# A change to a kernel

A Trainium2 kernel in Tile. Each change is traced through the code before it is run; then its result is given, and at the end why.

## The inputs

From the reference program:

~~~python
D_MODEL = 2048
BATCH = 1
SEQ = 512
DEPTH = 1
DEC_BATCH = 8
DEC_SEQ = 1
PAST_LEN = 2048
PAGE_SIZE = 128
N_META = 16
HG_WIDTH = D_MODEL // 2
AT_WIDTH = D_MODEL - HG_WIDTH
HG_DK = 128
HG_DV = 128
HG_HEADS = HG_WIDTH // HG_DV
HG_KW = HG_HEADS * HG_DK
AT_DQK = 64
AT_DV = 2 * AT_DQK
AT_HEADS = AT_WIDTH // AT_DV
AT_QKW = AT_HEADS * 2 * AT_DQK
N_BUCKETS = 32
MAX_DISTANCE = 128
MAX_EXACT = N_BUCKETS // 2
CHUNK = 64
Q_BLOCK = 128
RMS_EPS = 1e-6
NEG_INF = -1e30
PROJ_WIDTHS = [HG_KW, HG_KW, HG_WIDTH, HG_WIDTH, AT_QKW, AT_QKW, AT_WIDTH, AT_WIDTH]
D_IN = sum(PROJ_WIDTHS)
SPLIT_OFFSETS = [int(v) for v in np.cumsum(PROJ_WIDTHS)[:-1]]
kernel_name = "hymba_hgrn2_diffattn_decode_step"
_drawn_inputs = setup_inputs
def setup_inputs(seed: int = 0) -> dict:
    key = jax.random.key(seed)
    ks = jax.random.split(key, 16)
    n_pages = PAST_LEN // PAGE_SIZE
    n_phys = (5 * DEC_BATCH * n_pages + 3) // 4
    perm = jax.random.permutation(ks[5], n_phys)[:DEC_BATCH * n_pages]
    page_table = perm.reshape(DEC_BATCH, n_pages).astype(jnp.int32)
    f32 = jnp.float32
    return {
        "x_prompt": jax.random.normal(ks[0], (BATCH, SEQ, D_MODEL), f32),
        "x_sample": jax.random.normal(ks[1], (DEC_BATCH, DEC_SEQ, D_MODEL), f32),
        "cache_k": jax.random.normal(ks[2], (DEPTH, n_phys, PAGE_SIZE, AT_HEADS, 2 * AT_DQK), f32),
        "cache_v": jax.random.normal(ks[3], (DEPTH, n_phys, PAGE_SIZE, AT_HEADS, AT_DV), f32),
        "state_hgrn": 0.3 * jax.random.normal(ks[4], (DEPTH, DEC_BATCH, HG_HEADS, HG_DK, HG_DV), f32),
        "page_table": page_table,
        "meta_tokens": jax.random.normal(ks[6], (N_META, D_MODEL), f32),
        "rel_bias": 0.1 * jax.random.normal(ks[7], (N_BUCKETS, AT_HEADS), f32),
        "hgrn_lb": 0.1 * jax.random.normal(ks[8], (DEPTH + 1, HG_KW), f32),
        "norm_g": 1.0 + 0.02 * jax.random.normal(ks[9], (DEPTH, D_MODEL), f32),
        "w_in": jax.random.normal(ks[10], (DEPTH, D_MODEL, D_IN), f32) * D_MODEL ** -0.5,
        "hgrn_norm_g": 1.0 + 0.02 * jax.random.normal(ks[11], (DEPTH, HG_DV), f32),
        "diff_norm_g": 1.0 + 0.02 * jax.random.normal(ks[12], (DEPTH, AT_DV), f32),
        "diff_lambda": 0.1 * jax.random.normal(ks[13], (DEPTH, 4, AT_DQK), f32),
        "w_out": jax.random.normal(ks[14], (DEPTH, D_MODEL, D_MODEL), f32) * D_MODEL ** -0.5,
        "final_norm_g": 1.0 + 0.02 * jax.random.normal(ks[15], (D_MODEL,), f32),
    }
def setup_inputs(seed=0):
    import zlib
    import numpy as np
    out = dict(_drawn_inputs(seed))
    spreads = {}
    factors = {'rel_bias': 2.863,
     'hgrn_norm_g': 6.319,
     'diff_norm_g': 8.0,
     'diff_lambda': 8.0,
     'final_norm_g': 2.722}
    for name, (base, spread) in spreads.items():
        noise = np.random.default_rng([zlib.crc32(name.encode()), seed]).standard_normal(out[name].shape)
        drawn = base * np.exp(spread * noise) if base else spread * noise
        out[name] = __import__('jax').numpy.asarray(drawn.astype(out[name].dtype))
    for name, factor in factors.items():
        out[name] = (out[name] * factor).astype(out[name].dtype)
    return out
~~~

## The kernel

This version passes the check below. Parts that the changes do not touch are left out, as marked.

~~~python
import math
from contextlib import ExitStack
import numpy as np
import concourse.bass as bass
import concourse.tile as tile
from concourse import mybir
from concourse._compat import with_exitstack
F32 = mybir.dt.float32
F32R = mybir.dt.float32r
U32 = mybir.dt.uint32
I32 = mybir.dt.int32
AF = mybir.ActivationFunctionType
ALU = mybir.AluOpType
AX = mybir.AxisListType
P = 128
D = 2048
KC = D // P
SEQ = 512
NS = 8
NM = 16
CK = NM + SEQ + NS
CQ = SEQ + NS
S0 = SEQ
K0 = NM + SEQ
NKEY = NM + SEQ
H = 8
NPG = 16
NPHYS = 160
CHUNK = 64
EPS = 1e-6
NEG = -1e30
LAM_INIT = 0.8 - 0.6 * math.exp(-0.3 * 0)
W = 656
def rel_bucket(n):
    n = np.maximum(n, 0)
    nl = np.maximum(n, 16).astype(np.float32)
    large = 16 + (np.log(nl / np.float32(16)) / np.float32(math.log(128 / 16)) * np.float32(16)).astype(np.int32)
    return np.where(n < 16, n, np.minimum(large, 31))
def shape_constants():
    ident = np.eye(P, dtype=np.float32)
# ... lines 41 to 56 left out
OF = W
NOH = W + 3 * P
class Clock:
    LATENCY = 0.15
    def __init__(self):
        self.now = dict.fromkeys(("pe", "dve", "act", "pool", "dma"), 0.0)
        self.written, self.read = {}, {}
        self.rings = {}
    def __getitem__(self, e):
        return self.now[e]
    def tile(self, t, tag, bufs):
        ring = self.rings.setdefault(tag, [])
        name = t.tensor.name
        if len(ring) == bufs:
            old = ring.pop(0)
            self.read[name] = max(self.read.get(old, (0.0, ""))[0], self.written.get(old, (0.0, ""))[0]), ""
        ring.append(name)
        return t
    def issue(self, e, cost, outs, ins):
        start = self.now[e]
        for table, aps in ((self.written, ins + outs), (self.read, outs)):
            for ap in aps:
                t, by = table.get(ap.tensor.name, (0.0, e))
                if by != e:
                    start = max(start, t + self.LATENCY)
        self.now[e] = end = start + cost
        for ap in ins:
            n = ap.tensor.name
            self.read[n] = max(self.read.get(n, (0.0, "")), (end, e))
        for ap in outs:
            self.written[ap.tensor.name] = end, e
    def arrive(self, ap, mb):
        start = max(self.now["dma"], self.now["pe"], self.now["dve"])
        self.now["dma"] = start + mb * 3.0
        self.written[ap.tensor.name] = self.now["dma"] + 2.0, "dma"
class Counted:
    def __init__(self, eng, clock, name):
        self.eng, self.clock, self.name = eng, clock, name
    def __getattr__(self, op):
        f = getattr(self.eng, op)
        def call(*a, **k):
            r = f(*a, **k)
            aps = [x for x in a if hasattr(x, "free_size")]
            outs = [x for x in (k.get("out"), k.get("accum_out")) if x is not None]
            if "out" not in k:
                outs.append(aps.pop(0))
            ins = aps + [x for n, x in k.items() if hasattr(x, "free_size") and n not in ("out", "accum_out")]
            n = (ins[0] if op == "tensor_reduce" else outs[-1] if "out" not in k else outs[0]).free_size()
            if self.name == "pe":
                t = 0.11 if op == "transpose" else n / 2400 + 0.004 if ap_dtype(ins[0]) == F32R else 0.2 if n == 1 else max(0.11, n / 600)
            elif self.name == "dve":
                t = 0.065 + n / 960 + (0.06 if op in ("scalar_tensor_tensor", "tensor_tensor_reduce") else 0)
            elif self.name == "act":
                t = 0.07 + n / 1200
            else:
                t = n / 410
            self.clock.issue(self.name, t, outs, ins)
            return r
        return call
def ap_dtype(ap):
    return ap.dtype
@with_exitstack
def layer_kernel(ctx: ExitStack, tc: tile.TileContext, A):
    nc = tc.nc
    PSUM = bass.MemoryType.PSUM
    cp = ctx.enter_context(tc.tile_pool(name="const", bufs=1))
    big = ctx.enter_context(tc.tile_pool(name="big", bufs=1))
    wp = ctx.enter_context(tc.tile_pool(name="wp", bufs=2))
    mp = ctx.enter_context(tc.tile_pool(name="mp", bufs=1))
    sm = ctx.enter_context(tc.tile_pool(name="sm", bufs=2))
    psd = ctx.enter_context(tc.tile_pool(name="psd", bufs=3, space=PSUM))
    pst = ctx.enter_context(tc.tile_pool(name="pst", bufs=2, space=PSUM))
    pss = ctx.enter_context(tc.tile_pool(name="pss", bufs=2, space=PSUM))
    psv = ctx.enter_context(tc.tile_pool(name="psv", bufs=1, space=PSUM))
    dr = ctx.enter_context(tc.tile_pool(name="dr", bufs=1, space=bass.MemoryType.DRAM))
    clock = Clock()
    V, G, T = Counted(nc.vector, clock, "dve"), Counted(nc.gpsimd, clock, "pool"), Counted(nc.tensor, clock, "pe")
    load, store = nc.sync.dma_start, nc.scalar.dma_start
    EXPLN = "natural_log_exp_and_others"
    table = [None]
    def expln():
        if table[0] != EXPLN:
            nc.scalar.preload_act_table_set(EXPLN)
            table[0] = EXPLN
            clock.now["act"] += 1.3
    class Act(Counted):
        def activation(self, out, in_, func, **k):
            if func in (AF.Exp, AF.Ln):
                expln()
            elif func in (AF.Silu, AF.Sigmoid):
                if table[0] != func:
                    clock.now["act"] += 1.3
                table[0] = func
            return Counted.__getattr__(self, "activation")(out, in_, func, **k)
    S = Act(nc.scalar, clock, "act")
    expln()
    def tp(name):
        return clock.tile(pst.tile([P, 512], F32, name=name, tag="tp"), "tp", 2)
    def sc(name):
        return clock.tile(pss.tile([P, 512], F32, name=name, tag="sc"), "sc", 2)
    pre = ctx.enter_context(ExitStack())
    hw = pre.enter_context(tc.tile_pool(name="pre", bufs=1))
    ident = cp.tile([P, P], F32, name="ident")
    load(out=ident, in_=A["cst"][:, 0:P])
    xn = [P, P, P, P, NM + NS]
    xs = [None] * 5
    def load_x(j):
        xs[j] = hw.tile([P, D], F32, name=f"x{j}", tag=f"L{j % 4}")
        load(out=xs[j], in_=A["x_prompt"][0, j * P:(j + 1) * P, :])
    grow = hw.tile([1, D], F32, name="grow", tag="grow")
    store(out=grow, in_=A["norm_g"])
    rowg = hw.tile([KC, P], F32, name="rowg", tag="rowg")
    store(out=rowg, in_=A["norm_g"][0].rearrange("(k p) -> k p", p=P))
    xs4 = hw.tile([NM + NS, D], F32, name="x4", tag="L3")
    xs[4] = xs4
    load(out=xs4[0:NM, :], in_=A["meta_tokens"])
    load(out=xs4[NM:NM + NS, :], in_=A["x_sample"][:, 0, :])
    load_x(0)
    load_x(1)
    ones = cp.tile([P, P], F32, name="ones")
    G.memset(ones, 1.0)
    eps = cp.tile([P, 1], F32, name="eps")
    G.memset(eps, EPS)
    gB = hw.tile([P, D], F32, name="gB", tag="gB")
    warm = psv.tile([P, 512], F32, name="warm", tag="pv")
    def keep_warm(n):
        for _ in range(n):
            T.matmul(warm[:, :P], ones, ones, start=True, stop=True)
    GK = 4
    NPB = 6
    NG = KC // GK
    LEAD = 3
    def win(o):
        return A["w_in"][0, :, o * P:(o + 1) * P]
    HQ, HF, HI, HG, AQ, AK, AV, AG = (8 * i for i in range(8))
    blocks = []
    MID = NM + SEQ // 2
# ... lines 194 to 208 left out
    NIN = len(blocks)
    LASTP = ((0, 256), (256, CQ))
    for n in range(KC):
        blocks.append((f"o{n}", A["w_out"][0, :, n * P:(n + 1) * P], ((0, 256), (256, CQ)) if n < KC - 1 else LASTP))
    NB = len(blocks)
    raws, parts, psums = {}, {}, {}
    def load_raw(i):
        b, z = divmod(i, 2)
        if b < NB:
            raws[i] = wp.tile([P, KC // 2, P], F32, name="raw", tag="raw", bufs=3)
            clock.arrive(raws[i], 0.5)
            (store if i > 2 else load)(out=raws[i], in_=blocks[b][1][z * D // 2:(z + 1) * D // 2, :].rearrange("(k p) n -> p k n", p=P))
    def split(u):
        if u >= NB * NG:
            return
        b, g = divmod(u, NG)
        i, z = divmod(u, NG // 2)
        raw = raws[i][:, z * GK:(z + 1) * GK, :]
        hi = clock.tile(wp.tile([P, GK, P], F32R, name="hi", tag="hi", bufs=4), "hi", 4)
        lo = clock.tile(wp.tile([P, GK, P], F32R, name="lo", tag="lo", bufs=4), "lo", 4)
        S.copy(hi, raw)
        (V if lo_on_dve(b, g) else G).tensor_tensor(lo, raw, hi.bitcast(F32), op=ALU.subtract)
        parts[u] = (hi, lo)
        if z == 0 and i:
            load_raw(i + 2)
    def lo_on_dve(b, g):
        return True
    def group(u, mh, ml, only=None):
        b, g = divmod(u, NG)
        halves = blocks[b][2]
        keep = only is not None and only < len(halves) - 1
        if b not in psums:
            psums[b] = [clock.tile(psd.tile([P, c1 - c0], F32, name="ps", tag="ps"), "ps", 3) for c0, c1 in halves]
        hi, lo = parts[u] if keep else parts.pop(u)
        for z, ((c0, c1), ps) in enumerate(zip(halves, psums[b])):
            if only not in (None, z):
                continue
            for kk in range(GK):
                k = g * GK + kk
                T.matmul(ps, hi[:, kk, :], mh[g][:, kk, c0:c1], start=k == 0, stop=False)
                T.matmul(ps, hi[:, kk, :], ml[g][:, kk, c0:c1], start=False, stop=False)
            for kk in range(GK):
                k = g * GK + kk
                T.matmul(ps, lo[:, kk, :], mh[g][:, kk, c0:c1], start=False, stop=k == KC - 1)
    load_raw(0)
    xh = [big.tile([P, GK, CK], F32R, name=f"xh{g}", tag=f"xh{g}") for g in range(NG)]
    xl = [big.tile([P, GK, CK], F32R, name=f"xl{g}", tag=f"xl{g}") for g in range(NG)]
    junk = mp.tile([P, D], mybir.dt.bfloat16, name="junk", tag="aq")
    turn = [0]
    stats = {}
    def norm_stat(j):
        n = xn[j]
        ss = stats[j] = sm.tile([P, 1], F32, name="ss", bufs=5)
        S.activation(junk[:n], xs[j][:n], AF.Square, accum_out=ss[:n])
        S.activation(ss[:n], ss[:n], AF.Ln, scale=1.0 / D, bias=eps[:n])
        S.activation(ss[:n], ss[:n], AF.Exp, scale=-0.5)
    def norm_scale(j, q):
        cs = slice(q * 512, (q + 1) * 512)
        V.scalar_tensor_tensor(xs[j][:, cs], xs[j][:, cs], stats[j], gB[:, cs], op0=ALU.mult, op1=ALU.mult)
    def to_columns(j, g):
        turn[0] += 1
        t = (tp if turn[0] % 2 else sc)("t_x")
        for kk in range(GK):
            T.transpose(t[:, kk * P:(kk + 1) * P], xs[j][:, (g * GK + kk) * P:(g * GK + kk + 1) * P], ident)
        t3 = t.rearrange("p (k c) -> p k c", c=P)
        cs = slice(NM + j * P, NM + (j + 1) * P)
        S.copy(xh[g][:, :, cs], t3)
        V.tensor_tensor(xl[g][:, :, cs], t3, xh[g][:, :, cs].bitcast(F32), op=ALU.subtract)
# ... lines 277 to 287 left out
    tg = psd.tile([P, 512], F32, name="t_gx", tag="ps")
    T.transpose(tg[:, 0:KC], rowg, ident[:KC, :KC])
    gx = hw.tile([P, KC], F32, name="gx", tag="gx")
# ... lines 291 to 293 left out
    t = psd.tile([P, 512], F32, name="t_xs", tag="ps")
# ... lines 295 to 306 left out
    x24 = hw.tile([P, KC, 24], F32, name="x24", tag="x24")
    V.tensor_tensor(x24, t[:, :KC * 24].rearrange("p (k c) -> p k c", c=24), gx.unsqueeze(2).to_broadcast([P, KC, 24]), op=ALU.mult)
    def small_columns(g):
        for c0, c1, s0, s1 in ((0, NM, 0, NM), (K0, CK, NM, NM + NS)):
            xv = x24[:, g * GK:(g + 1) * GK, s0:s1]
            G.tensor_copy(xh[g][:, :, c0:c1], xv)
            G.tensor_tensor(xl[g][:, :, c0:c1], xv, xh[g][:, :, c0:c1].bitcast(F32), op=ALU.subtract)
# ... lines 314 to 358 left out
    rows = hw.tile([18, P], F32, name="rows", tag="rows")
    load(out=rows[0:16, :], in_=A["hgrn_lb"].rearrange("r (h p) -> (r h) p", p=P))
    load(out=rows[16:17, :], in_=A["hgrn_norm_g"])
    load(out=rows[17:18, :], in_=A["diff_norm_g"])
    oh = hw.tile([33, NOH], F32, name="oh", tag="oh")
    load(out=oh, in_=A["oh"])
    relb = hw.tile([33, H], F32, name="relb", tag="relb")
    V.memset(relb[32:33, :], NEG)
    load(out=relb[0:32, :], in_=A["rel_bias"])
    dl = hw.tile([P, 256], F32, name="dl", tag="dl")
    load(out=dl, in_=A["diff_lambda"].rearrange("a b c -> a (b c)").to_broadcast([P, 256]))
    ptab = cp.tile([1, P], I32, name="ptab")
    load(out=ptab, in_=A["page_table"].rearrange("(o s) p -> o (s p)", o=1))
    cst = cp.tile([P, P + CK], F32, name="cst")
    load(out=cst, in_=A["cst"][:, P:])
    pairm = cst[:, 0:P].bitcast(U32)
    scanm = cst[:, P:P + CK]
    dp = hw.tile([P, 2, 64], F32, name="dp", tag="dp")
    dlv = dl.rearrange("p (a b c) -> p a b c", a=2, b=2)
    nlam = cp.tile([P, 1], F32, name="nlam")
    lb = cp.tile([P, H], F32, name="lb")
    lb1 = cp.tile([P, H], F32, name="lb1")
    bm = cp.tile([P, 3, H], F32, name="bm")
    bdec = cp.tile([P, NPG, 2 * H], F32, name="bdec")
    b_far, b_near, b_new = bm[:, 0, :], bm[:, 1, :], bm[:, 2, :]
    rowd = dr.tile([H, W], F32, name="rowd")
    skew = dr.tile([H, P * W], F32, name="skew")
    gat = cp.tile([P, 1], F32, name="gat")
    cols = cp.tile([P, 18], F32, name="cols")
    ghg = cols[:, 16:17]
    def small_constants():
# ... lines 390 to 394 left out
        dsum = sm.tile([P, 2], F32, name="dsum", bufs=1)
        V.tensor_reduce(dsum, dp, axis=AX.X, op=ALU.add)
        lbm = sm.tile([P, H], F32, name="lbm", bufs=1)
        lbe = sm.tile([P, 2, H], F32, name="lbe", bufs=1)
        lbr = cols[:, 0:16].rearrange("p (r h) -> p r h", r=2)
        V.tensor_tensor(lbm, lbr[:, 0, :], lbr[:, 1, :], op=ALU.max)
        V.tensor_tensor(lbe, lbr, lbm.unsqueeze(1).to_broadcast([P, 2, H]), op=ALU.subtract)
# ... lines 402 to 404 left out
        brow = hw.tile([H, W], F32, name="brow", tag="brow")
# ... lines 406 to 432 left out
    aq = mp.tile([P, H, CQ], F32, name="aq")
    ak = [None] * H
    hgm = [None] * H
    akS = cp.tile([P, NS, H], F32, name="akS")
    avS = cp.tile([P, NS, H], F32, name="avS")
    oSa = cp.tile([P, NS, H], F32, name="oSa")
    oSh = cp.tile([P, H, NS], F32, name="oSh")
    wnew = cp.tile([P, NS, H], F32, name="wnew")
    snew = cp.tile([P, NS, H, 2], F32, name="snew")
    gSh = cp.tile([P, H, NS], F32, name="gSh")
    gSa = cp.tile([P, H, NS], F32, name="gSa")
    amask = [cp.tile([P, P], F32, name=f"am{i}") for i in range(2)]
    ktail = [cp.tile([P, 2 * NM], F32, name=f"kt{i}") for i in range(2)]
    for a in amask + ktail:
        G.memset(a, 0.0)
    slot = [0]
    flags = {}
    threads = []
    pages = []
    def flag(name):
        flags[name] = slot[0]
    def spawn(gen, *after, first=False):
        threads.insert(0 if first else len(threads), [gen, list(after), 0])
    def step_threads():
        ran = False
        for th in list(threads):
            if th[2] > slot[0] or any(flags.get(f, slot[0]) >= slot[0] for f in th[1]):
                continue
            ran = True
            try:
                w = next(th[0])
                th[2] = slot[0] + (w if isinstance(w, int) else 1)
                th[1] = [] if w is None or isinstance(w, int) else [w] if isinstance(w, str) else list(w)
            except StopIteration:
                threads.remove(th)
        return ran
    LATE, SOON = (3.0, 1.5, 4.0, 4.0), 0.0
    def fill():
        ph = 0 if "av0" not in flags else 1 if "attn7" not in flags else 2 if "hgrn7" not in flags else 3
        while clock["dve"] < clock["pe"] + LATE[ph]:
            i = done[0]
            if i < len(loaded) and clock.written[loaded[i].tensor.name][0] > clock["pe"] + SOON:
                break
            if not page_step():
                break
    def later(slots, **k):
        def gen():
            yield slots
            store(**k)
        spawn(gen())
    qd = dr.tile([NS, H * P], F32, name="qd")
    hvd = [dr.tile([NS, P], F32, name=f"hvd{h}") for h in range(H)]
    ck = A["cache_k"][0].rearrange("g t h d -> g t (h d)")
    cv = A["cache_v"][0].rearrange("g t h d -> g t (h d)")
    scs, qbs, ws, accs = {}, {}, {}, {}
    AHEAD = NPB - 1
    KA = 3
    steps = [("k", s, g) for s in range(KA) for g in range(NPG)]
    for s in range(NS):
        ks = [("k", s + KA, g) for g in range(NPG)] if s + KA < NS else []
        vs = [("v", s, g) for g in range(NPG)]
        if s:
            steps += ks[:2] + [x for i in range(NPG) for x in vs[i:i + 1] + ks[i + 2:i + 3]]
        else:
            steps += vs[:2] + [x for i in range(NPG) for x in ks[i:i + 1] + vs[i + 2:i + 3]]
    loaded = []
    done = [0]
    def load_pages(upto):
        while len(loaded) < min(upto, len(steps)):
            kind, s, g = steps[len(loaded)]
            i = s * NPG + g
            t = pg.tile([P, H * P], F32, name="pgt", tag="pg", bufs=NPB)
            r = nc.sync.value_load(ptab[0:1, i:i + 1], min_val=0, max_val=NPHYS - 1)
            load(out=t, in_=(ck if kind == "k" else cv)[bass.ds(r, 1), :, :].rearrange("o t c -> (o t) c"))
            loaded.append(t)
            clock.arrive(t, 0.5)
    half = [0]
    def load_q(s):
        if s < NS:
            qbs[s] = pg.tile([P, H * P], F32, name="qb", tag="acc" if s == 1 else "qb")
            clock.arrive(qbs[s], 0.5)
            load(out=qbs[s], in_=qd[s:s + 1, :].to_broadcast([P, H * P]))
    def page_step():
        i = done[0]
        if i >= len(steps):
            return False
        kind, s, g = steps[i]
        z = half[0]
        if z == 0:
            if kind == "k" and (flags.get("q", slot[0]) >= slot[0] or g == 0 and s >= KA and f"w{s - KA}" not in flags):
                return False
            if kind == "v" and (f"w{s}" not in flags or g == 0 and s and flags.get(f"pv{s - 1}", slot[0]) >= slot[0]):
                return False
            load_pages(i + 1)
            if g == 0 and kind == "k":
                scs[s] = sm.tile([P, NPG + 1, 2 * H], F32, name="scd", bufs=KA)
            elif g == 0:
                accs[s] = pg.tile([P, H, P], F32, name="acc", tag="acc")
        pt = loaded[i]
        if kind == "k":
            if z == 0:
                V.tensor_tensor(pt, pt, qbs[s], op=ALU.mult)
            else:
                V.tensor_reduce(scs[s][:, g, :], pt.rearrange("p (a d) -> p a d", d=64), axis=AX.X, op=ALU.add)
        else:
            acc, w = accs[s], ws[s]
            vt = pt.rearrange("p (h d) -> p h d", d=P)
            for h in range(z * H // 2, (z + 1) * H // 2):
                if g == 0:
                    V.tensor_scalar(acc[:, h, :], vt[:, h, :], w[:, g, h:h + 1], None, op0=ALU.mult)
                else:
                    V.scalar_tensor_tensor(acc[:, h, :], vt[:, h, :], w[:, g, h:h + 1], acc[:, h, :], op0=ALU.mult, op1=ALU.add)
        half[0] = 1 - z
        if z:
            if g == NPG - 1:
                if kind == "k":
                    if s != 1:
                        load_q(s + 1 if s else 2)
                    spawn(softmax_dec(s), "snew", *([f"w{s - 1}"] if s else []))
                else:
                    spawn(pv_end(s))
            done[0] += 1
            load_pages(i + 1 + AHEAD)
        return True
    def softmax_dec(s):
        sco = scs[s]
        scp = sco[:, 0:NPG, :]
        V.tensor_tensor(scp, scp, bdec, op=ALU.add)
        V.tensor_copy(sco[:, NPG, :], snew[:, s].rearrange("p h c -> p (h c)"))
        mx = sm.tile([P, 2 * H], F32, name="mx", bufs=1)
        V.tensor_reduce(mx, sco.rearrange("p g a -> p a g"), axis=AX.X, op=ALU.max)
        yield 2
        t = tp("t_mx")
        T.transpose(t[:2 * H, :P], mx, ident)
        m16 = sm.tile([2 * H, 1], F32, name="m16", bufs=1)
        V.tensor_reduce(m16, t[:2 * H, :P], axis=AX.X, op=ALU.max)
        yield 2
        t2 = tp("t_mb")
        T.matmul(t2[:, :2 * H], m16.to_broadcast([2 * H, P]), ident[:2 * H, :2 * H], start=True, stop=True)
        V.tensor_tensor(sco, sco, t2[:, :2 * H].unsqueeze(1).to_broadcast([P, NPG + 1, 2 * H]), op=ALU.subtract)
        yield
        S.activation(sco, sco, AF.Exp)
        yield
        rs = sm.tile([P, 2 * H], F32, name="rs", bufs=1)
        V.tensor_reduce(rs, scp.rearrange("p g a -> p a g"), axis=AX.X, op=ALU.add)
        yield 2
        t3 = tp("t_sum")
        T.matmul(t3[:, :2 * H], ones, rs, start=True, stop=True)
        cf = sm.tile([P, 2 * H], F32, name="cf", bufs=1)
        V.tensor_tensor(cf, t3[:, :2 * H], sco[:, NPG, :], op=ALU.add)
        V.reciprocal(cf, cf)
        c1 = cf.rearrange("p (h c) -> p h c", c=2)[:, :, 1]
        V.tensor_scalar(c1, c1, nlam, None, op0=ALU.mult)
        V.tensor_tensor(sco, sco, cf.unsqueeze(1).to_broadcast([P, NPG + 1, 2 * H]), op=ALU.mult)
        w = sm.tile([P, NPG, H], F32, name="wd", bufs=KA)
        scv = sco.rearrange("p g (h c) -> p g h c", c=2)
        V.tensor_tensor(w, scv[:, 0:NPG, :, 0], scv[:, 0:NPG, :, 1], op=ALU.add)
        V.tensor_tensor(wnew[:, s, :], scv[:, NPG, :, 0], scv[:, NPG, :, 1], op=ALU.add)
        ws[s] = w
        flag(f"w{s}")
    def pv_end(s):
        yield
        t = tp("t_o")
        for h in range(H):
            T.matmul(t[:, h:h + 1], accs[s][:, h, :], ones[:, 0:1], start=True, stop=True)
        S.copy(oSa[:, s, :], t[:, 0:H])
        flag(f"pv{s}")
    def decode_q():
        for b in range(2):
            qs = hw.tile([NS, 512], F32, name="qs", tag="t3", bufs=2)
            t = tp("t_q")
            for h in range(4):
                T.transpose(t[:NS, h * P:(h + 1) * P], aq[:, b * 4 + h, S0:S0 + NS], ident)
            S.activation(qs, t[:NS, :], AF.Copy, scale=-1.0)
            store(out=qd[:, b * 512:(b + 1) * 512], in_=qs)
        load_q(0)
        load_q(1)
        load_pages(AHEAD)
        flag("q")
        yield
    def decode_snew():
        pr = sm.tile([P, NS, H], F32, name="pr", bufs=1)
        G.tensor_tensor(pr, aq[:, :, S0:S0 + NS].rearrange("p h s -> p s h"), akS, op=ALU.mult)
        yield
        for c in range(2):
            cs = slice(c * 64, (c + 1) * 64)
            t = tp("t_sn")
            T.matmul(t[:, :NS * H], ones[cs, :], pr[cs].rearrange("p s h -> p (s h)"), start=True, stop=True)
            V.tensor_tensor(snew[:, :, :, c], b_new.unsqueeze(1).to_broadcast([P, NS, H]),
                            t[:, :NS * H].rearrange("p (s h) -> p s h", h=H), op=ALU.subtract)
        flag("snew")
        yield
    def to_tok(src, h, name, tag, dst, dst_s):
# ... lines 626 to 630 left out
        tok = hw.tile([P, 5, P], F32, name=name, tag=tag, bufs=2)
# ... lines 632 to 637 left out
    def k_out(h):
        to_tok(ak[h], h, "ktok", "t5", A["k_prompt"], A["k_sample"])
        yield
    def norm_chain(o, n, g, name, sq=None):
        if sq is None:
            sq = hw.tile([P, 512], F32, name="sq", tag="t6")[:, :n]
        S.activation(sq, o, AF.Square)
        yield
        t = tp("t_" + name)
        T.matmul(t[:, :n], ones, sq, start=True, stop=True)
        S.activation(sq, t[:, :n], AF.Ln, scale=1.0 / P, bias=eps)
        S.activation(sq, sq, AF.Exp, scale=-0.5)
        yield
        fill()
        V.scalar_tensor_tensor(o, o, g, sq, op0=ALU.mult, op1=ALU.mult)
    avs = {}
    def attn_head(h):
        av = avs[h]
        strip = hw.tile([P, 528], F32, name="strip", tag="t1", bufs=2)
        flat = skew[h]
        clock.arrive(strip, 0.25)
        load(out=strip, in_=bass.AP(tensor=flat.tensor, offset=flat.offset, ap=[[W - 1, P], [1, 528]]))
# ... lines 660 to 664 left out
        heads[h] = dict(h=h, strip=strip, vtok=vtok, nm=sm.tile([P, 3, 4], F32, name="nm"),
                        s1=sm.tile([P, 4, 2], F32, name="s1"))
# ... lines 667 to 669 left out
    def attn():
        live = {}
        for n in range(4 * H + 4):
# ... lines 673 to 678 left out
            if i4:
                a, jj = i4["head"], i4["j"]
                o = psv.tile([P, 512], F32, name="o", tag="pv")
# ... lines 682 to 689 left out
            if i3:
# ... lines 691 to 697 left out
                i3["wT"] = hw.tile([P, 512], F32, name="wT", tag="t4", bufs=2)
                S.copy(i3["wT"][:, :L2], t[:, :L2])
                i3["wmT"] = sm.tile([NM, P], F32, name="wmT")
# ... lines 701 to 706 left out
            if n < 4 * H:
                L = (j + 1) * P + NM
# ... lines 709 to 719 left out
            if i2:
# ... lines 721 to 723 left out
                r = sm.tile([P, 2], F32, name="r")
# ... lines 725 to 730 left out
            if n < 4 * H:
                a = head
                x0 = 384 - j * P
                for c in range(2):
                    p = hw.tile([P, NKEY], F32, name=f"p{c}", tag=f"t{2 + c}", bufs=3 - c)
# ... lines 736 to 745 left out
    def tl(n, tag, bufs):
        return hw.tile([P, CK], F32, name=n, tag=tag, bufs=bufs)
    def hgrn(h):
        f = fts[h]
        kx, b = tl("hk", "t1", 2), tl("hb", "t1", 2)
        S.activation(f, f, AF.Identity, scale=lb1[:, h:h + 1], bias=lb[:, h:h + 1])
        S.activation(kx, f, AF.Identity, scale=-1.0, bias=1.0)
        S.activation(f, f, AF.Ln)
        yield
        V.tensor_tensor_scan(b, scanm, f, 0.0, op0=ALU.mult, op1=ALU.add)
# ... lines 756 to 771 left out
        vt = tp("t_hvt")
        for j in range(4):
            T.transpose(vt[:, j * P:(j + 1) * P], v[:, NM + j * P:NM + (j + 1) * P], ident)
        hv8 = sm.tile([NS, P], F32, name="hv8", bufs=1)
        S.copy(hv8, t[:NS, 0:P])
        store(out=hvd[h], in_=hv8)
        vkm = sm.tile([NM, 2, P], F32, name="vkm", bufs=1)
        S.copy(vkm[:, 0, :], t[:NM, P:2 * P])
        vtok = hw.tile([P, 4, P], F32, name="hvtok", tag="t5", bufs=2)
        S.copy(vtok.rearrange("p j d -> p (j d)"), vt)
        yield
        sd = pg.tile([P, NS, P], F32, name="sd", tag="pg", bufs=NPB)
        clock.arrive(sd, 0.5)
        load(out=sd, in_=A["state_hgrn"][0, :, h].rearrange("s k v -> k s v"))
        vb = pg.tile([P, NS, P], F32, name="vb", tag="pg", bufs=NPB)
        clock.arrive(vb, 0.5)
        load(out=vb, in_=hvd[h].rearrange("(o s) d -> o s d", o=1).to_broadcast([P, NS, P]))
        kt = tp("t_hkt")
        for j in range(4):
# ... lines 791 to 794 left out
        ktok = hw.tile([P, 4, P], F32, name="hktok", tag="t4", bufs=2)
# ... lines 796 to 799 left out
        st = sm.tile([P, P], F32, name="st", tag="st", bufs=5)
# ... lines 801 to 803 left out
        o = mp.tile([P, CQ], F32, name="hgm", tag=f"ak{h}")
# ... lines 805 to 807 left out
        for j in range(5):
            if prev:
                am, s0, s1, jj = prev
                op = psv.tile([P, 512], F32, name="ho", tag="pv")
# ... lines 812 to 824 left out
            if j < 4:
# ... lines 826 to 829 left out
                s1 = sm.tile([P, P], F32, name="st", tag="st", bufs=5)
                V.scalar_tensor_tensor(s1, s0, eb[:, q0 + CHUNK - 1:q0 + CHUNK], u0[:, :P], op0=ALU.mult, op1=ALU.add)
                st = sm.tile([P, P], F32, name="st", tag="st", bufs=5)
# ... lines 833 to 849 left out
    def evac(ps, dst, name):
        for (c0, c1), p in zip(blocks[bidx[name]][2], ps):
            o_ = 0 if dst.free_size() == CK else NM
            S.activation(dst[:, c0 - o_:c1 - o_], p, AF.Copy, scale=-0.125 if name[:2] == "aq" else 1.0)
    bidx = {b[0]: i for i, b in enumerate(blocks)}
    def block_done(name, ps):
        kind, h = name[:2], int(name[2:]) if name[0] != "o" else 0
# ... lines 857 to 861 left out
        elif kind == "ak":
            ak[h] = mp.tile([P, CK], F32, name=f"ak{h}", tag=f"ak{h}")
# ... lines 864 to 868 left out
        elif kind == "av":
            avs[h] = hw.tile([P, CK], F32, name="av", tag="t0", bufs=1)
# ... lines 871 to 883 left out
        elif kind == "hq":
            qe = qes[h] = hw.tile([P, CQ], F32, name="qe", tag="t3", bufs=2)
# ... lines 886 to 890 left out
        elif kind in ("hg", "ag"):
            g = hw.tile([P, CQ], F32, name="gate", tag="t3", bufs=2)
# ... lines 893 to 901 left out
        else:
            out_block(int(name[1:]), ps)
    def gate(g, mix, gs, last=False):
        e = V if last else G
        e.tensor_tensor(mix[:, 0:SEQ], mix[:, 0:SEQ], g[:, 0:SEQ], op=ALU.mult)
        e.tensor_copy(gs, g[:, S0:CQ])
        yield
    mh, ml = [None] * NG, [None] * NG
    def mixed(k):
        return hgm[k] if k < H else aq[:, k - H, :]
    def mix_split(k, c0, c1):
        g, kk = divmod(k, GK)
        if mh[g] is None:
            mh[g] = big.tile([P, GK, CQ], F32R, name=f"mh{g}", tag=f"xh{g}")
            ml[g] = big.tile([P, GK, CQ], F32R, name=f"ml{g}", tag=f"xl{g}")
        hi, lo = mh[g][:, kk, c0:c1], ml[g][:, kk, c0:c1]
        S.copy(hi, mixed(k)[:, c0:c1])
        V.tensor_tensor(lo, mixed(k)[:, c0:c1], hi.bitcast(F32), op=ALU.subtract)
    def decode_norm(k0):
        o, g, gs = (oSh.rearrange("p h s -> p (h s)"), ghg, gSh) if k0 == 0 else (oSa.rearrange("p s h -> p (s h)"), gat, gSa)
        if k0:
            V.tensor_tensor(wnew, wnew, avS, op=ALU.mult)
            V.tensor_tensor(oSa, oSa, wnew, op=ALU.add)
        sq = sm.tile([P, NS * H], F32, name="sqs", bufs=1)
        yield from norm_chain(o, NS * H, g, "rs", sq)
        flag(f"dnorm{k0}")
    def decode_mix(gg):
        k0 = gg * GK % H
        gs, ov = (gSh, oSh) if gg < 2 else (gSa, oSa.rearrange("p s h -> p h s"))
        gv = gs[:, k0:k0 + GK, :]
        V.tensor_tensor(gv, gv, ov[:, k0:k0 + GK, :], op=ALU.mult)
        V.tensor_copy(mh[gg][:, :, S0:CQ], gv)
        V.tensor_tensor(ml[gg][:, :, S0:CQ], gv, mh[gg][:, :, S0:CQ].bitcast(F32), op=ALU.subtract)
    NQ = 4
    QW = D // NQ
    xr, xsm, stat = {}, {}, {}
    def out_load(q):
        xr[q] = hw.tile([P, 4, QW], F32, name=f"xr{q}", tag=f"xr{q}")
        load(out=xr[q], in_=A["x_prompt"][0, :, q * QW:(q + 1) * QW].rearrange("(j p) d -> p j d", p=P))
        xsm[q] = hw.tile([NS, QW], F32, name=f"xsm{q}", tag=f"xsm{q}")
        load(out=xsm[q], in_=A["x_sample"][:, 0, q * QW:(q + 1) * QW])
    def out_block(n, ps):
        y = hw.tile([P, CQ], F32, name="y", tag="y", bufs=2)
        S.copy(y[:, 0:256], ps[0])
        S.copy(y[:, 256:CQ], ps[1])
        spawn(out_tok(n, y), f"o{n}")
    def squares(q, j0, j1, s):
        for j in range(j0, j1):
            square(xr[q][:, j, :], P, stat[0][:, j, q:q + 1], j % 2)
        if s:
            square(xsm[q], NS, stat[0][:NS, 4, q:q + 1], True)
    def square(x, n, out, on_act):
        if on_act:
            junk = sc("junk")
            S.activation(junk[:n, :QW], x, AF.Square, accum_out=out)
        else:
            V.tensor_tensor_reduce(vjunk[:n], x, x, 1.0, 0.0, op0=ALU.mult, op1=ALU.add, accum_out=out)
    def add_res(n, y, j0, j1, s):
        q, c = divmod(n, KC // NQ)
        cs = slice(c * P, (c + 1) * P)
        t = tp("t_y")
        for j in range(j0, j1):
            T.transpose(t[:, j * P:(j + 1) * P], y[:, j * P:(j + 1) * P], ident)
        xc = xr[q][:, j0:j1, cs]
        V.tensor_tensor(xc, xc, t[:, j0 * P:j1 * P].rearrange("p (j d) -> p j d", d=P), op=ALU.add)
        if s:
            t = tp("t_ys")
            T.transpose(t[:NS, :P], y[:, S0:CQ], ident)
            V.tensor_tensor(xsm[q][:, cs], xsm[q][:, cs], t[:NS, :P], op=ALU.add)
    def out_tok(n, y):
        q, c = divmod(n, KC // NQ)
        add_res(n, y, 0, 4, True)
        if c == KC // NQ - 1:
            yield
            squares(q, 0, 4, True)
            yield
            gq = gfin[:, q * QW:(q + 1) * QW]
            G.tensor_tensor(xr[q], xr[q], gq.unsqueeze(1).to_broadcast([P, 4, QW]), op=ALU.mult)
            G.tensor_tensor(xsm[q], xsm[q], gq[:NS], op=ALU.mult)
        yield
    def out_last(z, ps):
# ... lines 983 to 986 left out
        if z == 0:
            stat["y"] = hw.tile([P, CQ], F32, name="y", tag="y", bufs=2)
            stat["r"] = sm.tile([P, 5], F32, name="rfin", bufs=1)
# ... lines 990 to 998 left out
        S.activation(rs, rs, AF.Ln, scale=1.0 / D, bias=eps)
        S.activation(rs, rs, AF.Exp, scale=-0.5)
# ... lines 1001 to 1024 left out
    for u in range(NG, (NB - 1) * NG):
        slot[0] += 1
        b, g = divmod(u, NG)
        if b == 5 and g == 0:
# ... lines 1029 to 1031 left out
            pg = mid.enter_context(tc.tile_pool(name="pg", bufs=1))
            hw = mid.enter_context(tc.tile_pool(name="hw", bufs=1))
        if b == NIN - 1 and g == 1:
            while any(f"hnorm{h}" not in flags for h in range(H)) or any(f"dnorm{k0}" not in flags for k0 in (0, H)):
                step_threads()
                page_step()
                slot[0] += 1
        if b == NIN and g == 0:
            mid.close()
            hw = ctx.enter_context(tc.tile_pool(name="epi", bufs=1))
            gfin = hw.tile([P, D], F32, name="gfin")
            store(out=gfin, in_=A["final_norm_g"].rearrange("(o d) -> o d", o=1).to_broadcast([P, D]))
            stat[0] = sm.tile([P, 5, NQ], F32, name="stat", bufs=1)
            out_load(0)
            vjunk = hw.tile([P, QW], F32, name="vjunk")
# ... lines 1047 to 1063 left out
        fill()
    while threads:
        slot[0] += 1
        step_threads()
    b = NB - 1
# ... lines 1069 to 1075 left out
    for ins in list(nc.cur_bb.bb.instructions):
        e = ins.engine
        if e in last:
            tc.add_manual_dep(ins, last[e].name, mybir.DependencyInfo(mybir.DependencyClass.NoSync, mybir.DependencyReason.DATA),
                              reason="order of issue")
        last[e] = ins
_INS = ["x_prompt", "x_sample", "cache_k", "cache_v", "state_hgrn", "page_table", "meta_tokens", "rel_bias",
        "hgrn_lb", "norm_g", "w_in", "hgrn_norm_g", "diff_norm_g", "diff_lambda", "w_out", "final_norm_g"]
_OUTS = [("y_prompt", (1, SEQ, D)), ("y_sample", (NS, 1, D)), ("k_prompt", (1, 1, NM + SEQ, H, P)),
         ("v_prompt", (1, 1, NM + SEQ, H, P)), ("s_prompt", (1, 1, H, P, P)), ("k_sample", (1, NS, 1, H, P)),
         ("v_sample", (1, NS, 1, H, P)), ("s_sample", (1, NS, H, P, P))]
def kernel(**inputs):
# ... lines 1088 to 1093 left out
    for n, a in given.items():
        arrays[f"in_{n}"] = a
        aps[n] = nc.dram_tensor(f"in_{n}", a.shape, mybir.dt.from_np(a.dtype), kind="ExternalInput").ap()
    for n, shape in _OUTS:
        aps[n] = nc.dram_tensor(f"out_{n}", shape, F32, kind="ExternalOutput").ap()
# ... lines 1099 to 1103 left out
~~~

## The check

Each version is built for the chip and then run in the instruction-level simulator with its race detector on. The run must end, and the outputs must be finite and agree with the reference within bounds. A version can fail by a data race, a semaphore race, a deadlock, NaN or inf, wrong values, a read of memory that it has not written, or a refusal by the build. The simulator fills memory that was never written with NaN and refuses most reads of bytes that still belong to an earlier tile. Tile gives a tile its slot at its first write; tiles of one tag take their slots in the order in which the code first writes them, while other ready work may be reordered; a deadlock over slots is found when the kernel is built.

## Change 1, to the kernel above

~~~diff
--- before.py
+++ after.py
@@ -57,11 +57,13 @@
 OF = W
 NOH = W + 3 * P
 class Clock:
-    LATENCY = 0.15
+    LATENCY = 0.07
     def __init__(self):
         self.now = dict.fromkeys(("pe", "dve", "act", "pool", "dma"), 0.0)
         self.written, self.read = {}, {}
         self.rings = {}
+        self.held = [(0.0, 0.0)]
+        self.pool_held = 0.0
     def __getitem__(self, e):
         return self.now[e]
     def tile(self, t, tag, bufs):
@@ -72,14 +74,31 @@
             self.read[name] = max(self.read.get(old, (0.0, ""))[0], self.written.get(old, (0.0, ""))[0]), ""
         ring.append(name)
         return t
-    def issue(self, e, cost, outs, ins):
+    def port(self, t):
+        for a, b in self.held:
+            if a <= t < b:
+                t = b
+        return t
+    def issue(self, e, cost, outs, ins, latency=0.08, shared=False):
         start = self.now[e]
         for table, aps in ((self.written, ins + outs), (self.read, outs)):
             for ap in aps:
                 t, by = table.get(ap.tensor.name, (0.0, e))
                 if by != e:
                     start = max(start, t + self.LATENCY)
+        if e == "pool":
+            start = self.port(start)
+            self.pool_held = start + cost
+        elif shared:
+            start = max(start, self.pool_held)
+            a, b = self.held[-1]
+            self.held = self.held[-40:]
+            if start - b < 0.03:
+                self.held[-1] = (a, start + cost)
+            else:
+                self.held.append((start, start + cost))
         self.now[e] = end = start + cost
+        end += latency
         for ap in ins:
             n = ap.tensor.name
             self.read[n] = max(self.read.get(n, (0.0, "")), (end, e))
@@ -101,18 +120,36 @@
             if "out" not in k:
                 outs.append(aps.pop(0))
             ins = aps + [x for n, x in k.items() if hasattr(x, "free_size") and n not in ("out", "accum_out")]
-            n = (ins[0] if op == "tensor_reduce" else outs[-1] if "out" not in k else outs[0]).free_size()
+            n = max(ins[0].free_size(), 1) if op == "tensor_reduce" else (outs[-1] if "out" not in k else outs[0]).free_size()
+            late, shared = 0.08, False
+            from_psum = any(in_psum(x) for x in ins + outs)
+            wide = [x for x in ins if x.free_size() > 1 and not in_psum(x)]
             if self.name == "pe":
-                t = 0.11 if op == "transpose" else n / 2400 + 0.004 if ap_dtype(ins[0]) == F32R else 0.2 if n == 1 else max(0.11, n / 600)
+                late = 0.165
+                if op == "transpose":
+                    t = 0.11
+                elif ap_dtype(ins[0]) == F32R:
+                    t = max(0.11, n / 2400 + 0.0115)
+                else:
+                    t = 2 * max(0.118, n / 1200 + min(ins[0].free_size(), P) / 1200)
+                    if ins[0].partition_size() <= 64:
+                        t /= 2
             elif self.name == "dve":
-                t = 0.065 + n / 960 + (0.06 if op in ("scalar_tensor_tensor", "tensor_tensor_reduce") else 0)
+                two = op in ("scalar_tensor_tensor", "tensor_tensor_reduce")
+                one = op in ("tensor_scalar", "tensor_copy") and not from_psum
+                t = (0.13 if two or op == "tensor_scalar" else 0.075) + n / (1920 if one else 960) * (2 if op == "tensor_tensor_scan" else 1)
+                if op == "tensor_tensor_reduce":
+                    t += 0.13
+                shared = len(wide) >= 2 or one and n > 64
             elif self.name == "act":
-                t = 0.07 + n / 1200
+                t = n / 1200 + (0.055 if from_psum else 0.095) + (0.09 if hasattr(k.get("scale"), "free_size") or k.get("accum_out") is not None else 0)
             else:
-                t = n / 410
-            self.clock.issue(self.name, t, outs, ins)
+                t = 0.07 + n / 430
+            self.clock.issue(self.name, t, outs, ins, late, shared)
             return r
         return call
+def in_psum(ap):
+    return ap.space == bass.MemoryType.PSUM
 def ap_dtype(ap):
     return ap.dtype
 @with_exitstack
@@ -183,7 +220,7 @@
         for _ in range(n):
             T.matmul(warm[:, :P], ones, ones, start=True, stop=True)
     GK = 4
-    NPB = 6
+    NKB, NPB = 2, 2
     NG = KC // GK
     LEAD = 3
     def win(o):
@@ -227,12 +264,10 @@
         hi = clock.tile(wp.tile([P, GK, P], F32R, name="hi", tag="hi", bufs=4), "hi", 4)
         lo = clock.tile(wp.tile([P, GK, P], F32R, name="lo", tag="lo", bufs=4), "lo", 4)
         S.copy(hi, raw)
-        (V if lo_on_dve(b, g) else G).tensor_tensor(lo, raw, hi.bitcast(F32), op=ALU.subtract)
+        V.tensor_tensor(lo, raw, hi.bitcast(F32), op=ALU.subtract)
         parts[u] = (hi, lo)
         if z == 0 and i:
             load_raw(i + 2)
-    def lo_on_dve(b, g):
-        return True
     def group(u, mh, ml, only=None):
         b, g = divmod(u, NG)
         halves = blocks[b][2]
@@ -430,6 +465,7 @@
         flag("const")
     for g in range(NG):
         split(NG + g)
+    KA = 3
     aq = mp.tile([P, H, CQ], F32, name="aq")
     ak = [None] * H
     hgm = [None] * H
@@ -471,7 +507,7 @@
         ph = 0 if "av0" not in flags else 1 if "attn7" not in flags else 2 if "hgrn7" not in flags else 3
         while clock["dve"] < clock["pe"] + LATE[ph]:
             i = done[0]
-            if i < len(loaded) and clock.written[loaded[i].tensor.name][0] > clock["pe"] + SOON:
+            if i < len(kloaded) and any(clock.written[t.tensor.name][0] > clock["pe"] + SOON for t in (kloaded[i], qbs[ksteps[i][0]])):
                 break
             if not page_step():
                 break
@@ -485,75 +521,85 @@
     ck = A["cache_k"][0].rearrange("g t h d -> g t (h d)")
     cv = A["cache_v"][0].rearrange("g t h d -> g t (h d)")
     scs, qbs, ws, accs = {}, {}, {}, {}
-    AHEAD = NPB - 1
-    KA = 3
-    steps = [("k", s, g) for s in range(KA) for g in range(NPG)]
-    for s in range(NS):
-        ks = [("k", s + KA, g) for g in range(NPG)] if s + KA < NS else []
-        vs = [("v", s, g) for g in range(NPG)]
-        if s:
-            steps += ks[:2] + [x for i in range(NPG) for x in vs[i:i + 1] + ks[i + 2:i + 3]]
-        else:
-            steps += vs[:2] + [x for i in range(NPG) for x in ks[i:i + 1] + vs[i + 2:i + 3]]
-    loaded = []
-    done = [0]
-    def load_pages(upto):
-        while len(loaded) < min(upto, len(steps)):
-            kind, s, g = steps[len(loaded)]
-            i = s * NPG + g
-            t = pg.tile([P, H * P], F32, name="pgt", tag="pg", bufs=NPB)
-            r = nc.sync.value_load(ptab[0:1, i:i + 1], min_val=0, max_val=NPHYS - 1)
-            load(out=t, in_=(ck if kind == "k" else cv)[bass.ds(r, 1), :, :].rearrange("o t c -> (o t) c"))
-            loaded.append(t)
-            clock.arrive(t, 0.5)
+    VB = 2
+    NVB = NPG // VB
+    ksteps = [(s, g) for s in range(NS) for g in range(NPG)]
+    vsteps = [(s, n) for s in range(NS) for n in range(NVB)]
+    kloaded, vloaded = [], []
+    done, vdone = [0], [0]
+    def load_page(src, i, tag, bufs):
+        t = pg.tile([P, H * P], F32, name="pgt", tag=tag, bufs=bufs)
+        r = nc.sync.value_load(ptab[0:1, i:i + 1], min_val=0, max_val=NPHYS - 1)
+        load(out=t, in_=src[bass.ds(r, 1), :, :].rearrange("o t c -> (o t) c"))
+        clock.arrive(t, 0.5)
+        return t
+    def load_keys(upto):
+        while len(kloaded) < min(upto, len(ksteps)):
+            kloaded.append(load_page(ck, len(kloaded), "kp", NKB))
+    def load_values():
+        n = len(vloaded)
+        if n < len(vsteps):
+            s, m = vsteps[n]
+            vloaded.append([load_page(cv, s * NPG + m * VB + i, "pg", NPB) for i in range(VB)])
     half = [0]
     def load_q(s):
         if s < NS:
-            qbs[s] = pg.tile([P, H * P], F32, name="qb", tag="acc" if s == 1 else "qb")
+            qbs[s] = pg.tile([P, H * P], F32, name="qb", tag="qb")
             clock.arrive(qbs[s], 0.5)
             load(out=qbs[s], in_=qd[s:s + 1, :].to_broadcast([P, H * P]))
     def page_step():
         i = done[0]
-        if i >= len(steps):
+        if i >= len(ksteps):
             return False
-        kind, s, g = steps[i]
+        s, g = ksteps[i]
         z = half[0]
         if z == 0:
-            if kind == "k" and (flags.get("q", slot[0]) >= slot[0] or g == 0 and s >= KA and f"w{s - KA}" not in flags):
+            if flags.get("q", slot[0]) >= slot[0] or g == 0 and s >= KA and f"w{s - KA}" not in flags:
                 return False
-            if kind == "v" and (f"w{s}" not in flags or g == 0 and s and flags.get(f"pv{s - 1}", slot[0]) >= slot[0]):
-                return False
-            load_pages(i + 1)
-            if g == 0 and kind == "k":
+            load_keys(i + 1)
+            if g == 0:
                 scs[s] = sm.tile([P, NPG + 1, 2 * H], F32, name="scd", bufs=KA)
-            elif g == 0:
-                accs[s] = pg.tile([P, H, P], F32, name="acc", tag="acc")
-        pt = loaded[i]
-        if kind == "k":
-            if z == 0:
-                V.tensor_tensor(pt, pt, qbs[s], op=ALU.mult)
-            else:
-                V.tensor_reduce(scs[s][:, g, :], pt.rearrange("p (a d) -> p a d", d=64), axis=AX.X, op=ALU.add)
+        pt = kloaded[i]
+        if z == 0:
+            V.tensor_tensor(pt, pt, qbs[s], op=ALU.mult)
         else:
-            acc, w = accs[s], ws[s]
-            vt = pt.rearrange("p (h d) -> p h d", d=P)
-            for h in range(z * H // 2, (z + 1) * H // 2):
-                if g == 0:
-                    V.tensor_scalar(acc[:, h, :], vt[:, h, :], w[:, g, h:h + 1], None, op0=ALU.mult)
-                else:
-                    V.scalar_tensor_tensor(acc[:, h, :], vt[:, h, :], w[:, g, h:h + 1], acc[:, h, :], op0=ALU.mult, op1=ALU.add)
+            V.tensor_reduce(scs[s][:, g, :], pt.rearrange("p (a d) -> p a d", d=64), axis=AX.X, op=ALU.add)
         half[0] = 1 - z
         if z:
             if g == NPG - 1:
-                if kind == "k":
-                    if s != 1:
-                        load_q(s + 1 if s else 2)
-                    spawn(softmax_dec(s), "snew", *([f"w{s - 1}"] if s else []))
-                else:
-                    spawn(pv_end(s))
+                load_q(s + 1)
+                spawn(softmax_dec(s), "snew", *([f"w{s - 1}"] if s else []))
             done[0] += 1
-            load_pages(i + 1 + AHEAD)
+            load_keys(i + 1 + NKB)
         return True
+    def value_step(landed=True):
+        n = vdone[0]
+        if n >= len(vsteps) or n >= len(vloaded):
+            return
+        s, m = vsteps[n]
+        if flags.get(f"w{s}", slot[0]) >= slot[0] or m == 0 and s and flags.get(f"pv{s - 1}", slot[0]) >= slot[0]:
+            return
+        if landed and any(clock.written[t.tensor.name][0] > clock["pe"] for t in vloaded[n]):
+            return
+        po = tp("t_pv")
+        wb = [ws[s][:, m * VB + i:m * VB + i + 32 // H, :].rearrange("p g h -> p (g h)") for i in range(VB)]
+        for r in range(VB // 2):
+            for j in range(4):
+                i = 2 * r + j // 2
+                T.matmul(po[32 * j:32 * j + 32, :], wb[i], vloaded[n][i][:, j % 2 * 512:(j % 2 + 1) * 512],
+                         start=r == 0, stop=r == VB // 2 - 1)
+        if m == 0:
+            accs[s] = pg.tile([P, 512], F32, name="acc", tag="acc")
+            V.tensor_copy(accs[s], po)
+        else:
+            V.tensor_tensor(accs[s], accs[s], po, op=ALU.add)
+        vdone[0] += 1
+        def more():
+            yield 2
+            load_values()
+        spawn(more())
+        if m == NVB - 1:
+            spawn(pv_end(s))
     def softmax_dec(s):
         sco = scs[s]
         scp = sco[:, 0:NPG, :]
@@ -584,18 +630,21 @@
         c1 = cf.rearrange("p (h c) -> p h c", c=2)[:, :, 1]
         V.tensor_scalar(c1, c1, nlam, None, op0=ALU.mult)
         V.tensor_tensor(sco, sco, cf.unsqueeze(1).to_broadcast([P, NPG + 1, 2 * H]), op=ALU.mult)
-        w = sm.tile([P, NPG, H], F32, name="wd", bufs=KA)
+        w = sm.tile([P, NPG + 32 // H - 1, H], F32, name="wd", bufs=KA)
+        G.memset(w[:, NPG:, :], 0.0)
         scv = sco.rearrange("p g (h c) -> p g h c", c=2)
-        V.tensor_tensor(w, scv[:, 0:NPG, :, 0], scv[:, 0:NPG, :, 1], op=ALU.add)
+        V.tensor_tensor(w[:, 0:NPG, :], scv[:, 0:NPG, :, 0], scv[:, 0:NPG, :, 1], op=ALU.add)
         V.tensor_tensor(wnew[:, s, :], scv[:, NPG, :, 0], scv[:, NPG, :, 1], op=ALU.add)
         ws[s] = w
         flag(f"w{s}")
     def pv_end(s):
         yield
         t = tp("t_o")
-        for h in range(H):
-            T.matmul(t[:, h:h + 1], accs[s][:, h, :], ones[:, 0:1], start=True, stop=True)
-        S.copy(oSa[:, s, :], t[:, 0:H])
+        for c in range(4):
+            T.transpose(t[:, c * P:(c + 1) * P], accs[s][:, c * P:(c + 1) * P], ident)
+        parts_ = [bass.AP(tensor=t.tensor, offset=t.offset + o, ap=[list(t.ap[0]), [36, 2], [P + 1, 4]]) for o in (0, 64)]
+        V.tensor_copy(oSa[:, s, :].rearrange("p (a c) -> p a c", c=4), parts_[0])
+        V.tensor_tensor(oSa[:, s, :].rearrange("p (a c) -> p a c", c=4), oSa[:, s, :].rearrange("p (a c) -> p a c", c=4), parts_[1], op=ALU.add)
         flag(f"pv{s}")
     def decode_q():
         for b in range(2):
@@ -606,8 +655,8 @@
             S.activation(qs, t[:NS, :], AF.Copy, scale=-1.0)
             store(out=qd[:, b * 512:(b + 1) * 512], in_=qs)
         load_q(0)
-        load_q(1)
-        load_pages(AHEAD)
+        load_keys(NKB)
+        load_values()
         flag("q")
         yield
     def decode_snew():
@@ -780,10 +829,10 @@
         vtok = hw.tile([P, 4, P], F32, name="hvtok", tag="t5", bufs=2)
         S.copy(vtok.rearrange("p j d -> p (j d)"), vt)
         yield
-        sd = pg.tile([P, NS, P], F32, name="sd", tag="pg", bufs=NPB)
+        sd = pg.tile([P, NS, P], F32, name="sd", tag="sd")
         clock.arrive(sd, 0.5)
         load(out=sd, in_=A["state_hgrn"][0, :, h].rearrange("s k v -> k s v"))
-        vb = pg.tile([P, NS, P], F32, name="vb", tag="pg", bufs=NPB)
+        vb = pg.tile([P, NS, P], F32, name="vb", tag="vb")
         clock.arrive(vb, 0.5)
         load(out=vb, in_=hvd[h].rearrange("(o s) d -> o s d", o=1).to_broadcast([P, NS, P]))
         kt = tp("t_hkt")
@@ -1035,6 +1084,7 @@
             while any(f"hnorm{h}" not in flags for h in range(H)) or any(f"dnorm{k0}" not in flags for k0 in (0, H)):
                 step_threads()
                 page_step()
+                value_step(False)
                 slot[0] += 1
         if b == NIN and g == 0:
             mid.close()
@@ -1061,6 +1111,7 @@
                     mix_split(k, 0, SEQ)
                 decode_mix(g)
         step_threads()
+        value_step()
         fill()
     while threads:
         slot[0] += 1
~~~

### Trace

1. The diff, in order.
 - `Clock` and `Counted`: a new cost model (`LATENCY`, `port`, `held`, `latency`, `shared`). It emits no instruction, but steers `fill` and `value_step`.
 - `NKB, NPB = 2, 2`: the six-buffer `pg` ring becomes `kp` (2) and `pg` (2).
 - `split`: `lo` always on V. `KA = 3` moves up.
 - `fill`: also tests the arrival of `qbs`.
 - The joint `steps` list becomes `ksteps` (128) and `vsteps` (64 pairs of pages).
 - `load_q`: all on tag `qb`. `page_step`: keys only.
 - `value_step`: PE matmuls into a `tp` tile, V accumulation into `acc` [P,512].
 - `softmax_dec`: `wd` grows to [P,19,8], with a memset of its tail.
 - `pv_end`: four transposes and two strided PSUM reads.
 - `hgrn`: `sd` and `vb` get tags of their own. The main loop calls `value_step`.

2. Does the clock fail in itself? For `G.memset(w[:, NPG:, :], 0.0)`, `aps` holds one AP, popped into `outs`; `ins` is empty. `ins[0]` is read only for `tensor_reduce` and on PE, so memset is safe. `held` starts with one pair, so `self.held[-1]` exists. The fields `.space` and `partition_size` rest on builder code that is not printed.

3. Does the key ring hold? `decode_q` runs `load_q(0)`, then `load_keys(2)`: pages 0 and 1. When page 0 ends, `load_keys(0 + 1 + 2)` loads page 2 into page 0's slot, after that page's `tensor_reduce`. At i = 64, page 66 follows page 64. At i = 127, `min(130, 128)` loads nothing. Each new tile is written after the last reader of its slot in the code.

4. Is one `qb` slot enough? At g = 15 of sample s the last multiply by `qbs[s]` has been traced, then `load_q(s + 1)`. `fill` looks up `qbs[ksteps[i][0]]` only for i < `len(kloaded)`; at i = 16 `qbs[1]` exists, and at i = 128 the short circuit stops. Closed.

5. Are the value operands right? For m = 0, `wb[0]` is `w[:, 0:4, :]`, flattened to [128,32], and `wb[1]` is `w[:, 1:5, :]`. For m = 7, i = 1 the slice is 15:19, exactly the tile's end. Entries 16..18 come from the memset, and 0..15 from the add, so no NaN enters rows 8..31.
 With `VB // 2` = 1, r is only 0: j = 0..3 write partitions 0, 32, 64 and 96 with `start` and `stop` both true. One [P,512] fp32 tile is one 2 KiB bank; the Trainium skill's PSUM page makes the zero region bank by quadrant, so the four do not clear each other. K is 128 in each, so no two differ in row tile, and output starts at 0/32/64/96 are the legal column tiles in the TensorE page. The V add takes only one PSUM input.

6. Does `pv_end` pick the right cells? Head h = 4a + c lies in half a, chunk c, at accumulator row 32a + h = 36a + c for the first page and 64 more for the second. After transposing it sits at column 128c + 36a + c = 36a + 129c. The AP `[36, 2], [P + 1, 4]` with offsets 0 and 64 gives just that; the greatest is 64 + 36 + 387 = 487, below 512. Values agree.

7. Space: the old `pg`, `acc`, `qb` total 24 + 4 + 4 = 32 KiB; the new `kp`, `pg`, `qb`, `acc`, `sd`, `vb` total 8 + 8 + 4 + 2 + 4 + 4 = 30 KiB. The `wd` growth is 3 × 96 bytes. No growth problem there.

8. Does the value ring cycle? Step n consumes its two tiles, then `more()` loads the next pair two slots after its first turn. Loads follow the matmuls that free the slots. The `acc` reuse is gated by `pv{s - 1}`, set after the transposes. Both hold.

9. What ties `wd` (three buffers) to its readers? Formerly `steps` was one list: value pages of s were interleaved with key pages of s + 3, so the last read of `ws[s]` stood near the end of those keys, and `softmax_dec(s + 3)` came after. Now `page_step` is gated by `g == 0 and s >= KA and f"w{s - KA}" not in flags`, meaning that softmax s − 3 has ended; this protects `scd`. `softmax_dec(s)` is spawned after `"snew"` and `w{s - 1}`. Neither names `pv{s - 3}` or `vdone`. So `w` of s = 3 may be first written before the code has emitted the matmuls that read `w` of s = 0.

10. Would that merely wait? `G.memset` on the new `w` needs the old tile's release, which depends on all its accessors, including PE matmuls issued later. The V add into `w` is behind the same slot, and V's order is pinned by `add_manual_dep`. PE must first run the intervening `group` matmuls, which need `lo` tiles from that same V queue. V waits for PE and PE for V: a cycle.

11. Do keys really get ahead? Trips by hand: a value step at slot T spawns `more`; at T+1 it yields 2; at T+3 it loads. Two arrivals cost 2 × 1.5 + 2 = 5 µs after the greatest of the dma, pe and dve clocks. A slot's 24 matmuls cost about 24 × 0.12 = 2.9 µs, and `LATE` lets V run up to 4 µs ahead, so `landed` first holds near T+5. Eight steps make about 40 slots per sample.
 Keys: V costs about 2.3 µs a page, and `fill` may do several in a slot; with two buffers and about 3.5 µs of arrival, roughly two pages per three slots, or about 24 slots per sample. Values of s = 4 then end about 5 × 40 = 200 slots after `w0`, while `w7` is written about 7 × 24 = 168 after it. The order inverts.

12. Could slow keys save it? If attention and hgrn fill V, r slots per key sample above about 29 keep 5 × 40 below 7r. The drain loop favours values too: 32 half-page turns per key sample against 8 × 3 = 24. The bodies of `attn` and `hgrn` are partly left out, so the margin cannot be fixed.

13. The `sd` and `vb` slots of one buffer: the load of head h + 1 must follow the readers of head h. Those readers and the spawn conditions are left out, so nothing is concluded.

14. Weighing: indices, quadrants, written bytes and space close. The open fault is the `wd` ring, whose reuse no printed condition orders after its value reads; the estimated rates put the write first in late samples. It depends on the schedule, so a pass stays possible, but a cycle over slots found at the build is the likelier forecast.

Verdict before the run: it deadlocks (chance of passing: 42 in 100).

### Result

The version deadlocked.

~~~text
DeadlockException: Deadlock detected!
Tile wd_10715 (needed by I-10716, InstMemset from kernel.py::117) is waiting for a slot of tag 'wd' (without tag= or offset=, a tile's tag is its name) of pool 'sm' (bufs=3); all of that tag's slots are held by wd_6387, wd_7627, wd_9203.
Tile pgt_10731 (needed by I-10741, InstDMACopy from kernel.py::533) is waiting for a slot of tag 'kp' of pool 'pg' (bufs=2); all of that tag's slots are held by pgt_10515, pgt_10579.
If the tiles on a line above must be live at the same time, raise bufs= for their tag or give some of them another tag.
  line 1150, in kernel: with tile.TileContext(nc) as tc:
~~~

## Trying a fix

Steps 9 and 10 found it: wd_10715, first written by the memset I-10716, is a fourth weight tile while wd_6387, wd_7627 and wd_9203 hold the three slots. The kp line, pgt_10731 behind pgt_10515 and pgt_10579, follows likely from the same stopped V queue. `softmax_dec(s)` must wait for `pv{s - KA}`.

~~~diff
--- before.py
+++ after.py
@@ -569,5 +569,5 @@
             if g == NPG - 1:
                 load_q(s + 1)
-                spawn(softmax_dec(s), "snew", *([f"w{s - 1}"] if s else []))
+                spawn(softmax_dec(s), "snew", *([f"w{s - 1}"] if s else []), *([f"pv{s - KA}"] if s >= KA else []))
             done[0] += 1
             load_keys(i + 1 + NKB)
~~~

`pv{s - KA}` is set after that sample's last value matmul is traced, so every reader of the oldest `wd` slot precedes the new memset. Values of s - 3 need only earlier weights, so the flags form no cycle. Keys may pause and leave more work to the drain loop, which calls `value_step(False)`. No tile grows. The left-out readers of `sd` and `vb`, and the values themselves, remain the risk. Chance of passing: 77 in 100.

The patched version passed the check.

The pass shows that the wait for `pv{s - KA}` removes the deadlock; it proves neither the cause of the `kp` line nor anything on a chip, where the patched version was not run. The patch cures the fault, but holds back the whole softmax, giving up overlap with older values; a `yield` of that flag before `w` is allocated should do, though that form was not run. "need only earlier weights" is false: `value_step` also needs `pv{s - 4}` and loaded pages.

## Why change 1 failed

A slot is handed over at the new tile's first write, once all accessors of the old tile have run. That rule is Tile's; the message shows the wait at the first write, not the release. Before the change one `steps` list paced both streams: value pages stood among the key pages of the sample three later, and the softmax's yields likely put the new `w` behind the last value reads.

On a chip. The build stops while the instructions are being ordered, so no program exists and nothing reaches a chip.

The trace in hindsight. Steps 9 and 10 decided it. The result settles step 12's doubt: keys did overtake values. Step 11's rates rest on estimates and on left-out `attn` and `hgrn` work; no run shows them. Its T+5 also leaves out the lead that it names: 4 + 5 = 9 µs is more than three slots of 2.9 µs, so a load traced at full lead would give T+7. The main loop calls `step_threads` before `fill`, so the lead at the load may be smaller.

Step 3 is true of program order, yet `kp` is on the message's second line, likely as a consequence.

Step 8's "Both hold" covers the tags `pg` and `acc`, neither of which the message names (its 'pg' is the pool). Step 13's doubt about `sd` and `vb` is not raised by the message, and the patched version passed with those two tags unchanged. Step 9's account of the old list is loose: for s from 1 to 4 the last two value pages of s stood after the last key page of s + 3, so `softmax_dec(s + 3)` was spawned before them and only its `w`, written at least eight slots later, was likely to come after.

To carry over. When one ordered work list is split into two independently paced streams, check each ring that one stream writes and the other reads. Where the order on each engine is pinned and the last reader of the slot that a new tile will reuse needs work queued behind the new tile's first write, a gate or the order of the code must put that first write after that last reader, not merely after the earlier producer.
